# A change to a kernel

A Trainium2 kernel in Tile. Each change is traced through the code before it is run; then its result is given, and at the end why.

## The inputs

From the reference program:

~~~python
D_MODEL = 2048
BATCH = 1
SEQ = 128
DEPTH = 1
DEC_BATCH = 1
DEC_SEQ = 256
PAST_LEN = 128
GRID_W = 64
D_MIX = D_MODEL
D_HY = D_MIX // 2
HY_ORDER = 2
HY_SHORT = 3
HY_BANDS = 16
HY_EMB_DIM = 1 + 2 * HY_BANDS
HY_FILTER_HIDDEN = 64
HY_SIN_FREQ = 1.0
HY_WINDOW_SHIFT = 0.05
HY_DECAY_MIN = 3.07
HY_DECAY_MAX = 15.35
D_GDN = D_MIX - D_HY
GDN_HEADS = 8
GDN_DK = D_GDN // GDN_HEADS
GDN_DV = D_GDN // GDN_HEADS
GDN_SHORT = 3
GDN_CHUNK = 64
W_IN_COLS = 3 * D_HY + 4 * D_GDN + 4 * GDN_HEADS
D_FF = 5632
N_MOD = 9
RMS_EPS = 1e-6
POS_BASE = 10000.0
kernel_name = 'hyena_gdn_macaron_prefix_flow_step'
~~~

The reference program's inputs, by name, type and shape:

~~~text
x_prompt: float32 [1, 128, 2048]
x_sample: float32 [1, 256, 2048]
state_gdn: float32 [1, 1, 2, 8, 128, 128]
c: float32 [1, 2048]
c_ctx: float32 [2048]
ada_w: float32 [1, 2048, 18432]
ada_b: float32 [1, 18432]
norm_pre: float32 [1, 3, 2048]
norm_post: float32 [1, 3, 2048]
ffn_wg: float32 [1, 2, 2048, 5632]
ffn_wu: float32 [1, 2, 2048, 5632]
ffn_wd: float32 [1, 2, 5632, 2048]
w_in: float32 [1, 2048, 7200]
w_out: float32 [1, 2048, 2048]
hy_conv_w: float32 [1, 3, 3072]
hy_f_w1: float32 [1, 33, 64]
hy_f_b1: float32 [1, 64]
hy_f_w2: float32 [1, 64, 64]
hy_f_b2: float32 [1, 64]
hy_f_w3: float32 [1, 64, 4096]
hy_decay: float32 [1, 2, 1024]
hy_bias: float32 [1, 2, 1024]
hy_out_norm: float32 [1, 1024]
gdn_conv_w: float32 [1, 3, 3072]
gdn_a_log: float32 [1, 2, 8]
gdn_dt_bias: float32 [1, 2, 8]
gdn_o_norm: float32 [1, 128]
~~~

## The kernel

This version passes the check below. Parts that the changes do not touch are left out, as marked.

~~~python
import itertools
import math
from contextlib import ExitStack
import ml_dtypes
import numpy as np
import concourse.bass as bass
import concourse.tile as tile
from concourse import mybir
F32 = mybir.dt.float32
F32R = mybir.dt.float32r
BF16 = mybir.dt.bfloat16
AF = mybir.ActivationFunctionType
ALU = mybir.AluOpType
PSUM = bass.MemoryType.PSUM
DRAM = bass.MemoryType.DRAM
P = 128
D = 2048
KT = D // P
NP_ = 128
NS = 256
T = NP_ + NS
FF = 5632
NBLK = FF // 512
NMOD = 9
DH = 1024
HEADS = 8
EPS = 1e-6
GRID_W = 64
BANDS = 16
HID = 64
LEVELS = (2, 4, 8, 16, 32, 64)
SEG = ((0, NP_), (NP_, T))
_IN = ["x_prompt", "x_sample", "state_gdn", "c", "c_ctx", "ada_w", "ada_b", "norm_pre", "norm_post",
# ... lines 34 to 36 left out
_OUT = [(1, NP_, D), (1, NS, D), (1, 1, 2, HEADS, 128, 128)]
def constants():
    f4 = np.float32
    c = {}
    quarter = D // 4
    rows = NS // GRID_W
    r = np.repeat(np.arange(rows, dtype=f4), GRID_W)
    col = np.tile(np.arange(GRID_W, dtype=f4), rows)
    om = (f4(1.0) / np.power(f4(10000.0), np.arange(quarter, dtype=f4) / f4(quarter))).astype(f4)
    ar = (r[:, None] * om[None]).astype(np.float64)
    ac = (col[:, None] * om[None]).astype(np.float64)
    fr = np.concatenate([np.sin(ar), np.cos(ar)], axis=-1)[::GRID_W]
    fc = np.concatenate([np.sin(ac), np.cos(ac)], axis=-1)[:GRID_W]
    c["postok"] = np.concatenate([np.repeat(fr, GRID_W, axis=0), np.tile(fc, (rows, 1))], axis=1).astype(f4)
    by_feature = lambda a: a.T.reshape(8, P, -1).transpose(1, 0, 2).reshape(P, -1)
    c["pos"] = np.concatenate([by_feature(fr), by_feature(fc)], axis=1).astype(f4)
    i = np.arange(P)
    ident = np.eye(P)
    ones = np.ones((P, P))
    c["base"] = np.concatenate([ident, ones], axis=1).astype(f4)
    tri_f = (i[:, None] <= i[None, :]) * 1.0
    tri_b = (i[:, None] >= i[None, :]) * 1.0
    strict_f = (i[:, None] > i[None, :]) * 1.0
    strict_b = (i[:, None] < i[None, :]) * 1.0
    lv = np.zeros((P, len(LEVELS), P))
    for a, n in enumerate(LEVELS):
        blk, half = i // (2 * n), (i // n) % 2
        lv[:, a, :] = (blk[:, None] == blk[None, :]) & (half[:, None] != half[None, :])
    one = np.zeros((P, 2, P))
    one[:, 0, :] = -1.0 * ((i[:, None] % 2 == 0) & (i[None, :] == i[:, None] + 1))
    one[:, 1, :] = -1.0 * ((i[:, None] % 2 == 1) & (i[None, :] == i[:, None] - 1))
    c["tri"] = np.concatenate([tri_f, tri_b, strict_f, strict_b], axis=1).astype(f4)
    c["lv"] = np.concatenate([one.reshape(P, -1), lv.reshape(P, -1)], axis=1).astype(ml_dtypes.bfloat16)
    def dft(n, t, f):
        ang = math.pi * ((t[:, None] * (2 * f[None, :] + 1)) % (4 * n)) / (2 * n)
        fwd = np.concatenate([np.cos(ang), -np.sin(ang)], axis=1)
        return fwd, np.concatenate([np.cos(ang).T, -np.sin(ang).T], axis=1) / n
    fwd, inv = zip(dft(NP_, i, i), dft(NS, 2 * i, i), dft(NS, 2 * i + 1, i))
    c["fwd"] = np.concatenate(fwd, axis=1).astype(f4)
    c["inv"] = np.concatenate(inv, axis=1).astype(f4)
    feats, tt = [], []
    for n, part in ((NP_, np.arange(NP_)), (NS, np.arange(0, NS, 2)), (NS, np.arange(1, NS, 2))):
        idx = part.astype(f4)
        t = idx / f4(n - 1)
        bands = np.arange(1, BANDS + 1, dtype=f4)
        ang = (f4(2.0 * math.pi / n) * idx[:, None] * bands[None, :]).astype(f4).astype(np.float64)
        feats.append(np.concatenate([t[:, None], np.cos(ang), np.sin(ang)], axis=-1).T)
        tt.append(t)
    c["feats"] = np.concatenate(feats, axis=1).astype(f4)
    c["tneg"] = -np.stack(tt, axis=1).astype(f4)
    return c
class Builder:
    def __init__(self, ctx, tc, ins, outs):
        self.ctx, self.tc, self.nc = ctx, tc, tc.nc
        self.I, self.O = ins, outs
        self.side, self.rate, self.credit, self.gate, self.gd, self.hold = None, 0.0, 0.0, [], {}, None
    def pool(self, stack, name, bufs=1, **kw):
        return stack.enter_context(self.tc.tile_pool(name=name, bufs=bufs, **kw))
    def aux(self, name="aux"):
        return self.psa.tile([P, 512], F32, tag="aux", name=name)
    def acc(self):
        return self.psm.tile([P, T], F32, tag="mm", name="mm")
    def split(self, hi, lo, src, eng=None):
        self.nc.scalar.copy(out=hi, in_=src)
        return (eng or self.nc.vector).tensor_tensor(out=lo, in0=src, in1=hi, op=ALU.subtract)
    def unit(self, src, cols=256, spare=None):
        nk = src.shape[0] // P
        self.credit += self.rate
        while self.credit >= 1.0 and self.side is not None:
            self.credit -= 1.0
            if next(self.side, self) is self:
                self.side = None
        raw = self.wp.tile([P, 4, 256], F32, tag="raw", name="raw", bufs=3)
        if spare is None:
            hi = self.wp.tile([P, 4, 256], F32R, tag="hi", name="hi", bufs=3)
            lo = self.wp.tile([P, 4, 256], F32R, tag="lo", name="lo", bufs=3)
        else:
            hi, lo = (spare.tile([P, 4, 256], F32R, tag="aw", name=n, bufs=2) for n in ("hi", "lo"))
        if cols > 256:
            raw, hi, lo = (a.rearrange("p k n -> p (k n)").rearrange("p (k n) -> p k n", n=cols) for a in (raw, hi, lo))
        with ExitStack() as st:
            for i in self.gate:
                st.enter_context(self.tc.issue_after(i))
            if self.hold is not None:
                if self.hold[0] <= 0:
                    st.enter_context(self.tc.issue_after(self.hold[1]))
                self.hold[0] -= 1
            self.nc.sync.dma_start(out=raw[:, :nk, :cols], in_=src.rearrange("(k p) n -> p k n", p=P))
            self.split(hi[:, :nk, :cols], lo[:, :nk, :cols], raw[:, :nk, :cols])
        return hi, lo
    def mm3(self, out, w, k, c, xh, xl, first, last):
        hi, lo = w
        t = self.nc.tensor
        t.matmul(out, hi[:, k, c], xh, start=first, stop=False)
        t.matmul(out, hi[:, k, c], xl, start=False, stop=False)
        t.matmul(out, lo[:, k, c], xh, start=False, stop=last)
    def proj(self, mats, xh, xl, order=(0, 1, 2, 3)):
        mats = [(m + (256,))[:3] for m in mats]
        res = [[self.acc() for _ in range(max(1, m[2] // P))] for m in mats]
        for a, kg in enumerate(order):
            us = [self.unit(w[kg * 512:kg * 512 + 512, c0:c0 + n], n) for w, c0, n in mats]
            for k in range(4):
                kk = kg * 4 + k
                for pts, u, m in zip(res, us, mats):
                    for n, pt in enumerate(pts):
                        wd = min(P, m[2])
                        self.mm3(pt[:wd], u, k, slice(n * P, n * P + wd), xh[:, kk], xl[:, kk],
                                 a == 0 and k == 0, a == len(order) - 1 and k == 3)
        return res
    def setup(self):
        nc, I = self.nc, self.I
        cst = self.cst
        base = cst.tile([P, 256], F32, name="base")
        nc.scalar.dma_start(out=base, in_=I["base"])
        self.ident, self.ones = base[:, 0:P], base[:, P:2 * P]
        small = cst.tile([P, 4], F32, name="small")
        nc.vector.memset(small[:, 0:1], 2.0 ** -16)
# ... lines 154 to 156 left out
        self.pick = cst.tile([P, 2, 32], F32, name="pick")
        nc.gpsimd.memset(self.pick, 0.0)
        for v in range(2):
            nc.gpsimd.memset(self.pick[:, v, v:v + 1], 1.0)
        mh = cst.tile([P, 16], F32, name="mh")
        nc.vector.memset(mh, -0.5)
        self.mhalf = mh
        rows = [("c", I["c"].rearrange("b (r p) -> (b r) p", p=P), KT),
                ("cc", I["c_ctx"].rearrange("(r p) -> r p", p=P), KT),
                ("adab", I["ada_b"].rearrange("l (r p) -> (l r) p", p=P), 144),
# ... lines 167 to 172 left out
                ("gconv", I["gdn_conv_w"].rearrange("l j (r p) -> (l j r) p", p=P), 72)]
        tot, n0 = sum(n for _, _, n in rows), 2 * KT
        starts = [0] + list(range(n0, tot, P)) + [tot]
        vec = cst.tile([P, tot], F32, name="vec")
        rt = self.early(len(starts) - 1, P)
        self.vec = {}
        loads = []
# ... lines 180 to 193 left out
        def vectors(g):
            a, b = starts[g], starts[g + 1]
            pt = self.aux()
            nc.tensor.transpose(pt[:, :b - a], rt[:b - a, g, :], self.ident[:b - a, :b - a])
            nc.vector.tensor_copy(out=vec[:, a:b], in_=pt[:, :b - a])
        vectors(0)
        cs = cst.tile([P, KT, 32], F32, name="cs")
# ... lines 201 to 204 left out
        self.modT = cst.tile([P, NMOD, 2, KT], F32, name="modT")
# ... lines 206 to 217 left out
    def load_x(self, x):
        nc, I = self.nc, self.I
        rows = NS // GRID_W
        xt = self.big.tile([P, 3, D], F32, tag="b24", name="xtok")
# ... lines 222 to 227 left out
        pr = po[:, :8 * rows].rearrange("p (k r) -> p k r", k=8)
# ... lines 229 to 246 left out
    def first_mods(self, pool, x, hh, hl, work):
        nc = self.nc
        w = self.I["ada_w"][0][:, :2 * D].rearrange("r (m c) -> r m c", m=2)
        ab = pool.tile([P, 2, KT], F32, name="ab0")
# ... lines 251 to 253 left out
        for g in range(2):
            pa = self.psm.tile([P, 512], F32, tag="mm", name="ada")
            for kt in range(KT):
                aw = pool.tile([P, 2, DH], F32, tag="aw", name="aw", bufs=3)
# ... lines 258 to 282 left out
    def ada(self, m, pool, after=None):
        nc = self.nc
        w = self.I["ada_w"]
        acc = pool.tile([P, 2, D], F32, tag="acc", name="acc", bufs=1)
        for kt in range(KT):
            for hf in range(2):
                aw = pool.tile([P, DH], F32, tag="aw", name="aw", bufs=2)
# ... lines 290 to 306 left out
        sb = pool.tile([P, DH], F32, tag="aw", name="asb", bufs=2)[:, :512]
        nc.scalar.copy(out=sb, in_=pa)
        pt = self.aux()
# ... lines 310 to 317 left out
    def tokens(self, pool):
        nc, I = self.nc, self.I
        self.xt = self.big.tile([P, 3, D], F32, tag="b24", name="xt")
# ... lines 321 to 324 left out
        for t in (1, 2):
            for hf in range(2):
                c = slice(hf * DH, hf * DH + DH)
                e = pool.tile([P, DH], F32, tag="aw", name="pos", bufs=2)
# ... lines 329 to 331 left out
    def gate_rows(self, i):
        nc = self.nc
        pg = self.gp.tile([P, 2, KT], F32, tag="pg", name="pg", bufs=1)
        for v in range(2):
            nc.vector.tensor_tensor(out=pg[:, v], in0=self.modT[:, 3 * i + 2, v], in1=self.vec["post"][:, i * KT:i * KT + KT],
                                    op=ALU.mult)
        pt = self.aux()
        nc.tensor.transpose(pt[:2 * KT, :P], pg.rearrange("p v k -> p (v k)"), self.ident)
        sb = self.gp.tile([2 * KT, P], F32, tag="pgr", name="pgr", bufs=1)
        nc.scalar.copy(out=sb, in_=pt[:2 * KT, :P])
        self.gd[i] = self.dram.tile([2, KT, P], F32, name=f"gate{i}")
        nc.gpsimd.dma_start(out=self.gd[i].rearrange("v k f -> (v k) f"), in_=sb)
    def gate_load(self, i, pool):
        grow = pool.tile([P, 2, D], F32, tag="acc", name="grow", bufs=1)
        self.nc.gpsimd.dma_start(out=grow, in_=self.gd[i].rearrange("v k f -> v (k f)").partition_broadcast(P))
        return grow
    def drain_side(self):
        while self.side is not None:
            if next(self.side, self) is self:
                self.side = None
    def rms(self, pool, get, n, const, ring):
# ... lines 353 to 359 left out
        sb = ring()
        nc.vector.tensor_copy(out=sb, in_=ps[:, :T])
        pt = self.aux("tok")
        for t in range(3):
            nc.tensor.matmul(pt[:, t:t + 1], sb[:, t * P:t * P + P], const, start=True, stop=True)
        r = pool.tile([P, 2, 3], F32, tag="r6", name="r6", bufs=1)
# ... lines 366 to 368 left out
    def coef(self, pool, i):
        ab = pool.tile([P, 2, KT], F32, tag="ab", name="ab", bufs=2)
        g = self.vec["pre"][:, i * KT:i * KT + KT]
        for v in range(2):
            self.nc.vector.scalar_tensor_tensor(out=ab[:, v], in0=self.modT[:, 3 * i + 1, v], scalar=1.0, in1=g,
                                                op0=ALU.add, op1=ALU.mult)
        return ab
    def modulate(self, pool, i, k, ab, x, rb, hh, hl, eng=None):
        nc = self.nc
        h = pool.tile([P, T], F32, tag="h", name="h", bufs=3)
        nc.vector.tensor_tensor(out=h, in0=x[:, k], in1=rb[:, :T], op=ALU.mult)
        for v, (a, b) in enumerate(SEG):
            nc.scalar.activation(out=h[:, a:b], in_=h[:, a:b], func=AF.Identity,
                                 bias=self.modT[:, 3 * i, v, k:k + 1], scale=ab[:, v, k:k + 1])
        return self.split(hh[:, k], hl[:, k], h, eng)
    def operands(self):
        return (self.big.tile([P, KT, T], F32R, tag="b24", name="hh"),
                self.big.tile([P, KT, T], F32R, tag="b24", name="hl"))
    def spread(self, r):
        rb = self.aux("rb")
        for t in range(3):
            self.nc.tensor.matmul(rb[:, t * P:t * P + P], r[:, t:t + 1].to_broadcast([P, P]), self.ident, start=True, stop=True)
        return rb
    def norm_start(self, i, x, y, grow, hh=None, hl=None):
        nc = self.nc
        ss = self.gp.tile([P, 3, 3, 5], F32, tag="ss", name="ss", bufs=1)
        nc.vector.memset(ss, 0.0)
        nc.vector.memset(ss[:, :, 0, 4:5], D * EPS)
        self.f = dict(i=i, x=x, y=y, grow=grow, hh=hh, hl=hl, ss=ss, r={}, late=[], early=2 if i == 1 else 1)
        if hh is not None:
            self.f["ab"] = self.coef(self.gp, i)
    def post(self, t, q, src):
# ... lines 401 to 403 left out
        junk = self.gp.tile([P, 512], F32, tag="junk", name="junk", bufs=1)
        nc.scalar.activation(out=junk, in_=src, func=AF.Square, accum_out=ss[:, 0, q:q + 1])
        nc.vector.tensor_tensor(out=y, in0=src, in1=f["grow"][:, min(t, 1), c], op=ALU.mult)
        if f["hh"] is not None:
            junk = self.gp.tile([P, 512], F32, tag="junk", name="junk", bufs=1)
            nc.scalar.activation(out=junk, in_=y, func=AF.Square, accum_out=ss[:, 2, q:q + 1])
            junk = self.gp.tile([P, 512], F32, tag="sx", name="junk", bufs=1)
            nc.vector.scalar_tensor_tensor(out=junk, in0=y, scalar=2.0, in1=f["x"][:, t, c], op0=ALU.mult, op1=ALU.mult,
                                           accum_out=ss[:, 1, q:q + 1])
    def factors(self, t):
        nc, f = self.nc, self.f
        st = nc.vector.scalar_tensor_tensor
        r = self.gp.tile([P, 5], F32, tag="r5", name="r5", bufs=3)
# ... lines 417 to 425 left out
    def chunk(self, q, t):
# ... lines 427 to 429 left out
        c, ts = slice(q * 512, q * 512 + 512), slice(t * P, t * P + P)
# ... lines 431 to 433 left out
        pt = self.aux()
        for k in range(4):
            nc.tensor.transpose(pt[:, k * P:k * P + P], y[:, k * P:k * P + P], self.ident)
        h = self.gp.tile([P, 4, P], F32, tag="h", name="h", bufs=3)
        first, last, late = (q, t) == (0, 2), (q, t) == (3, 2), q == 0 and t < 2
# ... lines 439 to 483 left out
    def by_token(self, steps, finish, spare=None):
        pts = [self.psm.tile([P, 512], F32, tag="mm", name="mt") for t in range(3)]
# ... lines 486 to 506 left out
    def ffn(self, l, x, hh, hl, ada, last=False):
        nc = self.nc
        wg, wu, wd = (self.I[n][0, l] for n in ("ffn_wg", "ffn_wu", "ffn_wd"))
        yacc = self.big.tile([P, 3, D], F32, tag="b24", name="yacc")
        def down(js, gs):
            end = js[-1] == NBLK - 1
            for db in range(4):
# ... lines 514 to 516 left out
                def finish(t, pt):
                    y = yacc[:, t, c]
                    if end:
                        new = self.gp.tile([P, 512], F32, tag="ysum", name="ysum", bufs=2)
                        nc.vector.tensor_tensor(out=new, in0=pt, in1=y, op=ALU.add)
                        self.post(t, db, new)
                        if db == 3:
                            self.done(t)
                    elif js[0] == 0:
                        nc.vector.tensor_copy(out=y, in_=pt)
                    else:
                        nc.vector.tensor_tensor(out=y, in0=pt, in1=y, op=ALU.add)
                self.by_token(steps, finish, ada if end and db == 3 else None)
        def up_gate(j):
            gh = self.gp.tile([P, 4, T], F32R, tag="gh", name="gh", bufs=2)
            gl = self.gp.tile([P, 4, T], F32R, tag="gl", name="gl", bufs=2)
            for pp in range(2):
# ... lines 534 to 540 left out
                for n in range(2):
                    i = pp * 2 + n
                    sg = self.sg.tile([P, T], F32, tag="sg", name="sg", bufs=2)
                    nc.scalar.activation(out=sg, in_=pg[n], func=AF.Silu)
                    gt = self.sg.tile([P, T], F32, tag="gt", name="gt", bufs=2)
# ... lines 546 to 561 left out
        return hh, hl
    def sine(self, out, x, bias):
        nc = self.nc
        n = x.shape[0]
# ... lines 566 to 578 left out
    def filters(self, pool, loads):
# ... lines 580 to 590 left out
        tn = pool.tile([P, 3], F32, tag="tn", name="tn")
        nc.scalar.dma_start(out=tn, in_=I["tneg"])
        def last_layer(o, half):
            w3 = pool.tile([P, 2, 512], F32, tag="w3", name="w3", bufs=1)
            c0 = o * DH + half * 512
            for r in range(2):
                nc.gpsimd.dma_start(out=w3[r * HID:r * HID + HID],
                                    in_=I["hy_f_w3"][0].rearrange("h (d c) -> h d c", d=2)[:, :, c0:c0 + 512])
            return w3
        turns = [(o, half) for o in range(2) for half in range(2)]
        w3 = last_layer(*turns[0])
        slot = self.big.tile([P, 6, 2, 512], F32, tag="b24", name="slot")
# ... lines 603 to 609 left out
        h2 = pool.tile([P, T], F32, tag="h2", name="h2")
# ... lines 611 to 616 left out
        ha = pool.tile([P, T], F32R, tag="ha", name="ha")
        hb = pool.tile([P, T], F32R, tag="hb", name="hb")
        nc.scalar.copy(out=ha, in_=h2)
# ... lines 620 to 624 left out
        self.nrm = cst.tile([P, 2, 2, 8], F32, name="nrm")
        self.spec = self.dram.tile([2, 4, P, 3, 2, 256], F32, name="spec")
        tt = nc.vector.tensor_tensor
        for i, (o, half) in enumerate(turns):
            cs = slice(half * 512, half * 512 + 512)
            wf = pool.tile([P, 2, 512], F32R, tag="wf", name="wf", bufs=1)
# ... lines 631 to 635 left out
            ab = pool.tile([P, 3, 512], F32, tag="fab", name="fab", bufs=1)
            hsd = []
            for t in range(3):
                win = pool.tile([P, 512], F32, tag="win", name="win", bufs=2)
                nc.scalar.activation(out=win, in_=dec[:, o, cs], func=AF.Exp, scale=tn[:, t:t + 1])
                hf = []
                for d in range(2):
# ... lines 643 to 646 left out
                    h = pool.tile([P, 512], F32, tag=f"fh{d}", name="fh", bufs=1)
# ... lines 648 to 660 left out
            for j in range(4):
                js = slice(j * P, j * P + P)
                nc.tensor.matmul(pn[:, j:j + 1], ab[:, 0, js], self.ones[:, :1], start=True, stop=True)
                for t in (1, 2):
                    nc.tensor.matmul(pn[:, 4 + j:5 + j], ab[:, t, js], self.ones[:, :1], start=t == 1, stop=t == 2)
            nc.vector.reciprocal(out=self.nrm[:, o, :, half * 4:half * 4 + 4], in_=pn[:, :8].rearrange("p (g c) -> p g c", g=2))
            def put(slot, ev):
                for qq in range(2):
                    nc.scalar.dma_start(out=self.spec[o, half * 2 + qq, :, slot], in_=ev[:, :, qq * 256:qq * 256 + 256])
            ev = pool.tile([P, 2, 512], F32, tag="fev", name="fev", bufs=2)
            for e in range(2):
                pt = self.aux()
                nc.tensor.matmul(pt, fwd[:, 0, e * P:e * P + P], hsd[0][:, e], start=True, stop=True)
                nc.scalar.copy(out=ev[:, e], in_=pt)
            put(2, ev)
            yield
            lo, hi = (pool.tile([P, 2, 512], F32, tag="fev", name="fev", bufs=2) for _ in range(2))
            for e in range(2):
                pp = [self.aux(), self.aux()]
                for k in range(2):
                    nc.tensor.matmul(pp[k], fwd[:, 1 + k, e * P:e * P + P], hsd[1 + k][:, e], start=True, stop=True)
                nc.scalar.copy(out=lo[:, e], in_=pp[0])
                x, y = (pp[1], lo[:, e]) if e else (lo[:, e], pp[1])
                tt(out=hi[:, e], in0=x, in1=y, op=ALU.subtract)
                tt(out=lo[:, e], in0=lo[:, e], in1=pp[1], op=ALU.add)
            put(0, lo)
            put(1, hi)
            yield
    def conv3(self, u, pt, w):
        nc = self.nc
        nc.scalar.activation(out=u, in_=pt, func=AF.Identity, scale=w(1))
        for a, b in SEG:
            nc.vector.scalar_tensor_tensor(out=u[:, a + 1:b], in0=pt[:, a:b - 1], scalar=w(0), in1=u[:, a + 1:b],
                                           op0=ALU.mult, op1=ALU.add)
            nc.vector.scalar_tensor_tensor(out=u[:, a:b - 1], in0=pt[:, a + 1:b], scalar=w(2), in1=u[:, a:b - 1],
                                           op0=ALU.mult, op1=ALU.add)
    def gates(self, pl, pt):
        nc, I = self.nc, self.I
        sb = pl.tile([32, T], F32, tag="gsb", name="gsb")
        nc.scalar.copy(out=sb, in_=pt[:32, :])
        ta = self.aux()
        for t in range(3):
            nc.tensor.transpose(ta[:, t * 32:t * 32 + 32], sb[:, t * P:t * P + P], self.ident[:32, :32])
        v = ta[:, :96].rearrange("p (t d a h) -> p t d a h", t=3, d=2, a=2)
        prm = pl.tile([P, 2, 2, HEADS], F32, tag="gprm", name="gprm")
        nc.sync.dma_start(out=prm[:, 0], in_=I["gdn_a_log"][0].partition_broadcast(P))
        nc.sync.dma_start(out=prm[:, 1], in_=I["gdn_dt_bias"][0].partition_broadcast(P))
        nc.scalar.activation(out=prm[:, 0], in_=prm[:, 0], func=AF.Exp)
        mk = lambda nm: pl.tile([P, 2, 3, HEADS], F32, tag=nm, name=nm)
        x, e, s, s2, g, beta = (mk(n) for n in ("gx", "ge", "gs", "gs2", "gg", "gbeta"))
        tt, ts, st = nc.vector.tensor_tensor, nc.vector.tensor_scalar, nc.vector.scalar_tensor_tensor
        for d in range(2):
            tt(out=x[:, d], in0=v[:, :, d, 0, :], in1=prm[:, 1, d:d + 1, :].to_broadcast([P, 3, HEADS]), op=ALU.add)
            ts(out=beta[:, d], in0=v[:, :, d, 1, :], scalar1=-80.0, scalar2=None, op0=ALU.max)
        nc.scalar.activation(out=beta, in_=beta, func=AF.Exp, scale=-1.0)
        ts(out=beta, in0=beta, scalar1=1.0, scalar2=None, op0=ALU.add)
        nc.vector.reciprocal(out=beta, in_=beta)
        nc.scalar.activation(out=e, in_=x, func=AF.Abs)
        ts(out=e, in0=e, scalar1=80.0, scalar2=None, op0=ALU.min)
        nc.scalar.activation(out=e, in_=e, func=AF.Exp, scale=-1.0)
        ts(out=s, in0=e, scalar1=2.0, scalar2=None, op0=ALU.add)
        nc.vector.reciprocal(out=s, in_=s)
        tt(out=s, in0=s, in1=e, op=ALU.mult)
        tt(out=s2, in0=s, in1=s, op=ALU.mult)
        ts(out=e, in0=s2, scalar1=2.0 / 17.0, scalar2=2.0 / 15.0, op0=ALU.mult, op1=ALU.add)
        for n in (13, 11, 9, 7, 5, 3, 1):
            tt(out=e, in0=e, in1=s2, op=ALU.mult)
            ts(out=e, in0=e, scalar1=2.0 / n, scalar2=None, op0=ALU.add)
        tt(out=e, in0=e, in1=s, op=ALU.mult)
        st(out=g, in0=x, scalar=0.0, in1=e, op0=ALU.max, op1=ALU.add)
        for d in range(2):
            st(out=g[:, d], in0=g[:, d], scalar=-1.0, in1=prm[:, 0, d:d + 1, :].to_broadcast([P, 3, HEADS]),
               op0=ALU.mult, op1=ALU.mult)
        pc = self.aux()
        for d in range(2):
            gd = g[:, d].rearrange("p t h -> p (t h)")
            nc.tensor.matmul(pc[:, d * 24:d * 24 + 24], self.tri[d], gd, start=True, stop=True)
        nc.tensor.matmul(pc[:, 48:96], self.ones, g.rearrange("p d t h -> p (d t h)"), start=True, stop=True)
        flat = lambda a: a.rearrange("p d t h -> p (d t h)")
        egc, egl, ekd = (mk(n) for n in ("egc", "egl", "ekd"))
        cp = mk("gcp")
        nc.vector.tensor_copy(out=flat(cp), in_=pc[:, 0:48])
        tt(out=flat(ekd), in0=pc[:, 48:96], in1=flat(cp), op=ALU.subtract)
        nc.scalar.activation(out=flat(egc), in_=pc[:, 0:48], func=AF.Exp)
        nc.scalar.activation(out=flat(egl), in_=pc[:, 48:96], func=AF.Exp)
        nc.scalar.activation(out=ekd, in_=ekd, func=AF.Exp)
        negc = mk("negc")
        ts(out=negc, in0=egc, scalar1=-1.0, scalar2=None, op0=ALU.mult)
        self.gates_of = dict(g=g, beta=beta, egc=egc, egl=egl, ekd=ekd, negc=negc)
    def gdn_pair(self, pl, p, hh, hl, out):
        nc, I = self.nc, self.I
        tt, ts, st = nc.vector.tensor_tensor, nc.vector.tensor_scalar, nc.vector.scalar_tensor_tensor
        mm = nc.tensor.matmul
        win = I["w_in"][0]
        gcv = self.vec["gconv"]
        if p == 0:
            self.gbuf = self.big.tile([P, 2, 8, T], F32, tag="b24", name="gbuf")
        gb = self.gbuf[:, p % 2]
        qkv = gb[:, 0:4].rearrange("p (i h) t -> p i h t", i=2)
        ktok = gb[:, 4:6].rearrange("p a (b k) -> p (a b) k", k=P).rearrange("p (t h) k -> p t h k", t=3)
        vtok = gb[:, 6:8].rearrange("p a (b k) -> p (a b) k", k=P).rearrange("p (t h) k -> p t h k", t=3)
        vT = pl.tile([P, 2, T], F32, tag="vT", name="vT", bufs=1)
        for i in range(3):
            pts, = self.proj([(win, 3 * DH + i * DH + p * 256)], hh, hl)
            for n in range(2):
                u = qkv[:, i, n] if i < 2 else vT[:, n]
                tile_i = i * 8 + p * 2 + n
                self.conv3(u, pts[n], lambda j: gcv[:, j * 24 + tile_i:j * 24 + tile_i + 1])
                th = pl.tile([P, T], F32, tag="th", name="th", bufs=2)
                nc.scalar.activation(out=th, in_=u, func=AF.Tanh)
                st(out=u, in0=th, scalar=1.0, in1=u, op0=ALU.add, op1=ALU.mult)
            if i == 0:
                yield
            if i != 1:
                continue
            pn = self.aux("pn")
            for m in range(4):
                sq = pl.tile([P, T], F32, tag="th", name="gsq", bufs=2)
                nc.scalar.activation(out=sq, in_=qkv[:, m // 2, m % 2], func=AF.Square)
                mm(pn[32 * m:32 * m + 32, :T], self.ones[:, :32], sq, start=True, stop=True)
            sq = pl.tile([P, T], F32, tag="th", name="gsq", bufs=2)
            nc.scalar.copy(out=sq, in_=pn[:, :T])
            for t in range(3):
                nc.tensor.transpose(pn[:, t * P:t * P + P], sq[:, t * P:t * P + P], self.ident)
            nk = pl.tile([P, 2, 3, 2], F32, tag="nk", name="nk", bufs=2)
            rk = pl.tile([P, 2, 3, 2], F32, tag="rk", name="rk", bufs=2)
            fl = lambda a: a.rearrange("p i t h -> p (i t h)")
            ts(out=nk, in0=pn[:, :T].rearrange("p (t i n c) -> p i t n c", t=3, i=2, n=2)[:, :, :, :, 0], scalar1=EPS, scalar2=None, op0=ALU.add)
            nc.gpsimd.tensor_tensor(out=fl(rk), in0=fl(nk), in1=self.mhalf[:, :12], op=ALU.pow)
            tt(out=nk, in0=nk, in1=rk, op=ALU.mult)
            sqk = nk[:, 1]
            hs = slice(2 * p, 2 * p + 2)
            g = {k: v[:, :, :, hs] for k, v in self.gates_of.items()}
            sc = pl.tile([P, 3, 2, 3, 2], F32, tag="sc", name="sc", bufs=2)
            cj, bk, kd_s = sc[:, 0], sc[:, 1], sc[:, 2]
            for d in range(2):
                tt(out=bk[:, d], in0=g["beta"][:, d], in1=rk[:, 1], op=ALU.mult)
                tt(out=cj[:, d], in0=bk[:, d], in1=rk[:, 1], op=ALU.mult)
                tt(out=kd_s[:, d], in0=g["ekd"][:, d], in1=rk[:, 1], op=ALU.mult)
            yield
        for i, dst in ((1, ktok), (2, vtok)):
            for n in range(2):
                pt = self.aux()
                for t in range(3):
                    nc.tensor.transpose(pt[:, t * P:t * P + P], (qkv[:, 1, n] if i == 1 else vT[:, n])[:, t * P:t * P + P],
                                        self.ident)
                src = pt[:, :T].rearrange("p (t k) -> p t k", t=3)
                if i == 1:
                    nc.scalar.copy(out=dst[:, :, n], in_=src)
                else:
                    tt(out=dst[:, :, n], in0=src, in1=sqk[:, :, n:n + 1].to_broadcast([P, 3, P]), op=ALU.mult)
        out.update(p=p, qkv=qkv, ktok=ktok, vtok=vtok, g=g, cj=cj, bk=bk, kd_s=kd_s, rk=rk, hs=hs)
        yield
    def gdn_scan(self, pl, c, ymix):
        nc, I = self.nc, self.I
        tt, ts, st = nc.vector.tensor_tensor, nc.vector.tensor_scalar, nc.vector.scalar_tensor_tensor
        mm = nc.tensor.matmul
        p, qkv, ktok, vtok, g, cj, bk, kd_s, rk, hs = (
            c[k] for k in ("p", "qkv", "ktok", "vtok", "g", "cj", "bk", "kd_s", "rk", "hs"))
        dts, att = self.gdn_inverse(pl, qkv, g, cj, rk)
        def vnew(t_of, rhs):
            pv = self.aux("pv")
            for d in range(2):
                for h in range(2):
                    u = d * 2 + h
                    mm(pv[:, u * P:u * P + P], dts[t_of(d)][:, u], rhs(d, h), start=True, stop=True)
            vn = pl.tile([P, 4, P], F32, tag="vn", name="vn", bufs=2)
            for d in range(2):
                tt(out=vn[:, 2 * d:2 * d + 2], in0=pv[:, d * 256:d * 256 + 256].rearrange("p (h v) -> p h v", h=2),
                   in1=bk[:, d, t_of(d)].unsqueeze(2).to_broadcast([P, 2, P]), op=ALU.mult)
            return vn
        def state(t_of, vn, old):
            kd = pl.tile([P, 4, P], F32, tag="kd", name="kd", bufs=1)
# ... lines 834 to 837 left out
            for u in range(4):
                mm(pS[:, u * P:u * P + P], kd[:, u], vn[:, u], start=True, stop=True)
            S = pl.tile([P, 4, P], F32, tag="S", name="S", bufs=2)
            if old is None:
                nc.scalar.copy(out=S, in_=pS.rearrange("p (u v) -> p u v", u=4))
            else:
                for d in range(2):
                    for h in range(2):
                        u = d * 2 + h
                        st(out=S[:, u], in0=old[:, u], scalar=g["egl"][:, d, t_of(d), h:h + 1], in1=pS[:, u * P:u * P + P],
                           op0=ALU.mult, op1=ALU.add)
            return S
        osum = pl.tile([P, 3, 2, P], F32, tag="osum", name="osum", bufs=2)
        z0 = lambda d: 0
        vn = vnew(z0, lambda d, h: vtok[:, 0, h])
        po = self.aux("po")
        for h in range(2):
            for d in range(2):
                mm(po[:, h * P:h * P + P], att[0][:, d * 2 + h], vn[:, d * 2 + h], start=d == 0, stop=d == 1)
        nc.scalar.copy(out=osum[:, 0], in_=po[:, :256].rearrange("p (h v) -> p h v", h=2))
        S = state(z0, vn, None)
        for d in range(2):
            nc.gpsimd.dma_start(out=self.O[2][0, 0, d, hs].rearrange("h k v -> k h v"), in_=S[:, 2 * d:2 * d + 2])
        S = pl.tile([P, 4, P], F32, tag="S", name="S", bufs=2)
        for d in range(2):
            nc.gpsimd.dma_start(out=S[:, 2 * d:2 * d + 2], in_=I["state_gdn"][0, 0, d, hs].rearrange("h k v -> k h v"))
        for step in range(2):
# ... lines 865 to 872 left out
            v2 = pl.tile([P, 4, P], F32, tag="kd", name="v2", bufs=1)
            qs = pl.tile([P, 4, P], F32, tag="qs", name="qs", bufs=1)
# ... lines 875 to 893 left out
            if step == 0:
                S = state(t_of, vn, S)
        def finish():
            ss = pl.tile([P, 3, 3, 2], F32, tag="ss", name="ss", bufs=2)
            rq, ssum, fac = ss[:, 0], ss[:, 1], ss[:, 2]
            ts(out=rq, in0=rk[:, 0], scalar1=P ** -0.5, scalar2=None, op0=ALU.mult)
            for t in range(3):
                for h in range(2):
                    junk = pl.tile([P, P], F32, tag="junk", name="junk", bufs=1)
                    nc.scalar.activation(out=junk, in_=osum[:, t, h], func=AF.Square, accum_out=ssum[:, t, h:h + 1])
            tt(out=fac, in0=rq, in1=rq, op=ALU.mult)
            tt(out=fac, in0=fac, in1=ssum, op=ALU.mult)
            ts(out=fac, in0=fac, scalar1=1.0 / P, scalar2=EPS, op0=ALU.mult, op1=ALU.add)
            f6 = lambda a: a.rearrange("p t h -> p (t h)")
            nc.gpsimd.tensor_tensor(out=f6(fac), in0=f6(fac), in1=self.mhalf[:, :6], op=ALU.pow)
            tt(out=fac, in0=fac, in1=rq, op=ALU.mult)
            tt(out=osum, in0=osum, in1=fac.unsqueeze(3).to_broadcast([P, 3, 2, P]), op=ALU.mult)
            for h in range(2):
                pt = self.aux()
                for t in range(3):
                    nc.tensor.transpose(pt[:, t * P:t * P + P], osum[:, t, h], self.ident)
                y = ymix[:, 2 * p + h]
                st(out=y, in0=pt[:, :T], scalar=self.vec["onorm"], in1=y, op0=ALU.mult, op1=ALU.mult)
        return finish
    def gdn_gate(self, pl, p, hh, hl, ymix):
        nc = self.nc
        z, = self.proj([(self.I["w_in"][0], 6 * DH + p * 256)], hh, hl)
        for n in range(2):
            zs = pl.tile([P, T], F32, tag="th", name="zs", bufs=2)
            nc.scalar.activation(out=zs, in_=z[n], func=AF.Tanh, scale=0.5)
            nc.vector.scalar_tensor_tensor(out=ymix[:, 2 * p + n], in0=zs, scalar=1.0, in1=z[n], op0=ALU.add, op1=ALU.mult)
    def gdn_inverse(self, pl, qkv, g, cj, rk):
        nc = self.nc
        mm = nc.tensor.matmul
        tt, ts, st = nc.vector.tensor_tensor, nc.vector.tensor_scalar, nc.vector.scalar_tensor_tensor
        ats, atts, dts, dms, ps = [], [], [], [], []
        for t in range(3):
            tok = slice(t * P, t * P + P)
            pe = self.aux("pe")
            gm = pl.tile([P, 4, P], F32, tag="gm", name="gm", bufs=1)
            for d in range(2):
                for h in range(2):
                    u = d * 2 + h
                    ts(out=gm[:, u], in0=self.strict[d], scalar1=g["g"][:, d, t, h:h + 1], scalar2=None, op0=ALU.mult)
                    mm(pe[:, u * P:u * P + P], gm[:, u], self.tri[d], start=True, stop=True)
            et = pl.tile([P, 4, P], F32, tag="et", name="et", bufs=1)
            nc.scalar.activation(out=et, in_=pe.rearrange("p (u i) -> p u i", u=4), func=AF.Exp)
            for d in range(2):
                sgn = 1 if d == 0 else -1
                nc.gpsimd.affine_select(out=et[:, 2 * d:2 * d + 2], in_=et[:, 2 * d:2 * d + 2], pattern=[[0, 2], [sgn, P]],
                                        compare_op=ALU.is_ge, fill=0.0, base=0, channel_multiplier=-sgn)
            pg = self.aux("pg")
            for h in range(2):
                mm(pg[:, h * 256:h * 256 + 256], qkv[:, 1, h, tok], qkv[:, 0:2, h, tok], start=True, stop=True)
            at, ao, att = self.ring["at"](), self.ring["zc"](), self.ring["att"]()
            for d in range(2):
                for h in range(2):
                    u = d * 2 + h
                    st(out=(ao if d else at)[:, h], in0=pg[:, h * 256 + P:h * 256 + 256], scalar=cj[:, d, t, h:h + 1],
                       in1=et[:, u], op0=ALU.mult, op1=ALU.mult)
                    st(out=att[:, u], in0=pg[:, h * 256:h * 256 + P], scalar=rk[:, 1, t, h:h + 1], in1=et[:, u],
                       op0=ALU.mult, op1=ALU.mult)
            tt(out=at, in0=at, in1=ao, op=ALU.add)
            dt, dm = self.ring["dt"](), self.ring["dm"]()
            for d in range(2):
                tt(out=dt[:, 2 * d:2 * d + 2], in0=at, in1=self.one[:, d:d + 1].to_broadcast([P, 2, P]), op=ALU.mult)
            nc.gpsimd.tensor_tensor(out=dt, in0=dt, in1=self.ident.unsqueeze(1).to_broadcast([P, 4, P]), op=ALU.add)
            for lst, x in ((ats, at), (atts, att), (dts, dt), (dms, dm)):
                lst.append(x)
        ps = []
        for t in range(3):
            pt = self.aux("pb")
            for u in range(4):
                nc.tensor.transpose(pt[:, u * P:u * P + P], dts[t][:, u], self.ident)
            nc.scalar.copy(out=dms[t], in_=pt.rearrange("p (u i) -> p u i", u=4))
            ps.append([pt[:, c:c + 2 * P].rearrange("p (h i) -> p h i", h=2) for c in (0, 2 * P)])
        def mix(x, s, swap, h=None):
            o, n, step = x.offset, P // s // 2, s + 2 * P
            if swap:
                o, step = o + 2 * P, s - 2 * P
            if h is None:
                n *= 2
            else:
                o += h * P
            return bass.AP(x.tensor, o, [list(x.ap[0]), [2 * s, n], [step, 2], [1, s]])
        def blocks(x, s):
            return x.rearrange("p h (b k s) -> p (h b) k s", k=2, s=s)
# ... lines 981 to 1005 left out
        self.last = last.ins
        return dts, atts
    def long_conv(self, pl, u, o, q):
        nc = self.nc
        mm = nc.tensor.matmul
        tt, st = nc.vector.tensor_tensor, nc.vector.scalar_tensor_tensor
        sp = pl.tile([P, 3, 2, 256], F32, tag="sp", name="sp", bufs=1)
        nc.sync.dma_start(out=sp, in_=self.spec[o, q])
        tok = pl.tile([P, 3, 256], F32, tag="tok", name="tok", bufs=2)
# ... lines 1015 to 1024 left out
        pts = []
# ... lines 1026 to 1031 left out
        nc.scalar.copy(out=uf[:, 0], in_=pe)
        nc.scalar.copy(out=uf[:, 2], in_=pts[2])
# ... lines 1034 to 1036 left out
        w = pl.tile([P, 3, 256], F32, tag="w", name="w", bufs=1)
# ... lines 1038 to 1058 left out
    def hyena(self, pl, gt, hh, hl, ymix, x, xd):
# ... lines 1060 to 1062 left out
        cv = pl.tile([P, 2, 3, 2 * P], F32, tag="cv", name="cv")
# ... lines 1064 to 1068 left out
        self.hbuf = self.big.tile([P, 2, 2, 3, 2, 256], F32, tag="b24", name="hbuf")
        self.turn = 0
        cur = {}
        def part(i, q, pts=None):
            if pts is None:
                pts, = self.proj([(win, i * DH + q * 256)], hh, hl)
            u = pl.tile([P, 2, T], F32, tag=f"hx{min(i, 1)}", name="hx", bufs=3)
# ... lines 1076 to 1091 left out
        _, rb = self.rms(pl, lambda k: ymix[:, k], 8, self.c_dh, lambda: pl.tile([P, T], F32, tag="sq", name="sq", bufs=5))
# ... lines 1093 to 1096 left out
    def run(self):
        nc, tc, ctx, I = self.nc, self.tc, self.ctx, self.I
        self.cst = self.pool(ctx, "cst")
        self.wp = self.pool(ctx, "wp")
        self.dram = self.pool(ctx, "dram", space=DRAM)
        self.big = self.pool(ctx, "big", bufs=4)
        x = self.big.tile([P, KT, T], F32, tag="b24", name="x")
        xd = self.dram.tile([P, 3, D], F32, name="xd")
        y = None
        gst = ExitStack()
        with ExitStack() as st:
# ... lines 1108 to 1111 left out
            with ExitStack() as s2:
                sp = self.pool(s2, "start")
                tmp = self.big.tile([P, KT * T], F32, tag="b24", name="early")
                used = [0]
                def early(*shape):
                    n = math.prod(shape)
                    used[0] += n
                    a = tmp[:, used[0] - n:used[0]]
                    return a if len(shape) == 1 else a.rearrange("p (a b) -> p a b", a=shape[0])
                self.early = early
                setup = self.setup()
# ... lines 1123 to 1126 left out
                def tokens():
                    next(setup)
                    yield
                    for _ in load:
                        yield
                    self.xx, r = self.rms(self.cst, lambda k: x[:, k], KT, self.c_d,
                                          itertools.cycle([early(T) for _ in range(3)]).__next__)
                    rb = early(T)
                    nc.vector.tensor_copy(out=rb, in_=r[:, :T])
                    nc.vector.tensor_scalar(out=self.xx, in0=self.xx, scalar1=float(D), scalar2=None, op0=ALU.mult)
                    yield rb
# ... lines 1138 to 1145 left out
                def rest():
                    yield from self.tokens(ap)
                    for m in range(2, NMOD - 1):
                        yield from self.ada(m, ap)
                self.side, self.rate, self.credit = rest(), (7 + 32.0 * 6) / 230.0, 0.0
                hh, hl = self.ffn(0, lambda: self.xt, hh, hl, ap)
                self.rate = 0.0
            s1.close()
            gt = self.pool(gst, "gtab")
            tab = gt.tile([P, 4 * P], F32, name="tab")
            nc.sync.dma_start(out=tab, in_=I["tri"])
            self.tri = [tab[:, 0:P], tab[:, P:2 * P]]
            self.strict = [tab[:, 2 * P:3 * P], tab[:, 3 * P:4 * P]]
            lv = gt.tile([P, 2 + len(LEVELS), P], BF16, name="lv")
            nc.sync.dma_start(out=lv, in_=I["lv"].rearrange("p (a c) -> p a c", c=P))
            self.one, self.lv = lv[:, 0:2], lv[:, 2:]
            ymix = self.big.tile([P, KT, T], F32, tag="b24", name="ymix")
            with ExitStack() as s2:
                self.hyena(self.pool(s2, "hy"), gt, hh, hl, ymix, self.xt, xd)
            yd = self.dram.tile([P, 8, T], F32, name="yd")
            for k in range(8):
                nc.gpsimd.dma_start(out=yd[:, k], in_=ymix[:, k])
        with ExitStack() as st:
            self.psm = self.pool(st, "psm2", bufs=4, space=PSUM)
            self.psa = self.pool(st, "psa2", bufs=4, space=PSUM)
            with ExitStack() as s2:
                s2.enter_context(gst)
                pl = self.pool(s2, "gdn")
                yg = self.big.tile([P, KT, T], F32, tag="b24", name="yg")
                more = yg[:, 8:].rearrange("p a (b c) -> p (a b) c", c=P).rearrange("p (n u) c -> p n u c", u=4)
                self.ring = {}
                for i, (nm, u, n, extra) in enumerate((("at", 2, 3, 0), ("dm", 4, 2, 1), ("dt", 4, 4, 2), ("att", 4, 4, 2),
                                                       ("zc", 2, 3, 0), ("up", 2, 3, 0))):
                    own = pl.tile([P, n, u, P], F32, tag=nm, name=nm)
# ... lines 1180 to 1185 left out
                def gate(p):
                    self.gdn_gate(pl, p, hh, hl, yg)
                    ends[p]()
# ... lines 1189 to 1200 left out
                yh = self.big.tile([P, KT, T], F32R, tag="b24", name="yh")
                yl = self.big.tile([P, KT, T], F32R, tag="b24", name="yl")
# ... lines 1203 to 1213 left out
            yo = self.big.tile([P, 3, D], F32, tag="b24", name="yo")
            x = self.big.tile([P, 3, D], F32, tag="b24", name="x")
# ... lines 1216 to 1222 left out
                def finish(t, pt):
                    if db == 1:
                        self.post(t, 0, yo[:, t, :512])
                    self.post(t, db, pt)
                    if db == 3:
                        self.done(t)
# ... lines 1229 to 1231 left out
def program(tc, ins, outs):
    with ExitStack() as ctx:
        Builder(ctx, tc, ins, outs).run()
def kernel(**inputs):
# ... lines 1236 to 1241 left out
    for name, a in given.items():
        a = np.ascontiguousarray(a)
        arrays[f"in_{name}_dram"] = a
        ins[name] = nc.dram_tensor(f"in_{name}_dram", a.shape, mybir.dt.from_np(a.dtype), kind="ExternalInput").ap()
    for i, shape in enumerate(_OUT):
        outs.append(nc.dram_tensor(f"out_{i}_dram", shape, F32, kind="ExternalOutput").ap())
# ... lines 1248 to 1252 left out
~~~

## The check

Each version is built for the chip and then run in the instruction-level simulator with its race detector on. The run must end, and the outputs must be finite and agree with the reference within bounds. A version can fail by a data race, a semaphore race, a deadlock, NaN or inf, wrong values, a read of memory that it has not written, or a refusal by the build. The simulator fills memory that was never written with NaN and refuses most reads of bytes that still belong to an earlier tile. Tile gives a tile its slot at its first write; tiles of one tag take their slots in the order in which the code first writes them, while other ready work may be reordered; a deadlock over slots is found when the kernel is built.

## Change 1, to the kernel above

~~~diff
--- before.py
+++ after.py
@@ -56,8 +56,6 @@
     c["base"] = np.concatenate([ident, ones], axis=1).astype(f4)
     tri_f = (i[:, None] <= i[None, :]) * 1.0
     tri_b = (i[:, None] >= i[None, :]) * 1.0
-    strict_f = (i[:, None] > i[None, :]) * 1.0
-    strict_b = (i[:, None] < i[None, :]) * 1.0
     lv = np.zeros((P, len(LEVELS), P))
     for a, n in enumerate(LEVELS):
         blk, half = i // (2 * n), (i // n) % 2
@@ -65,7 +63,7 @@
     one = np.zeros((P, 2, P))
     one[:, 0, :] = -1.0 * ((i[:, None] % 2 == 0) & (i[None, :] == i[:, None] + 1))
     one[:, 1, :] = -1.0 * ((i[:, None] % 2 == 1) & (i[None, :] == i[:, None] - 1))
-    c["tri"] = np.concatenate([tri_f, tri_b, strict_f, strict_b], axis=1).astype(f4)
+    c["tri"] = np.concatenate([tri_f, tri_b], axis=1).astype(f4)
     c["lv"] = np.concatenate([one.reshape(P, -1), lv.reshape(P, -1)], axis=1).astype(ml_dtypes.bfloat16)
     def dft(n, t, f):
         ang = math.pi * ((t[:, None] * (2 * f[None, :] + 1)) % (4 * n)) / (2 * n)
@@ -109,9 +107,12 @@
         raw = self.wp.tile([P, 4, 256], F32, tag="raw", name="raw", bufs=3)
         if spare is None:
             hi = self.wp.tile([P, 4, 256], F32R, tag="hi", name="hi", bufs=3)
-            lo = self.wp.tile([P, 4, 256], F32R, tag="lo", name="lo", bufs=3)
+            lo = self.wp.tile([P, 4, 256], F32R, tag="lo", name="lo", bufs=3) if cols != 32 else None
         else:
             hi, lo = (spare.tile([P, 4, 256], F32R, tag="aw", name=n, bufs=2) for n in ("hi", "lo"))
+        if cols == 32:
+            hi = hi.rearrange("p k n -> p (k n)").rearrange("p (k n) -> p k n", n=64)
+            pair, hi, lo = hi, hi[:, :, :32], hi[:, :, 32:]
         if cols > 256:
             raw, hi, lo = (a.rearrange("p k n -> p (k n)").rearrange("p (k n) -> p k n", n=cols) for a in (raw, hi, lo))
         with ExitStack() as st:
@@ -123,7 +124,7 @@
                 self.hold[0] -= 1
             self.nc.sync.dma_start(out=raw[:, :nk, :cols], in_=src.rearrange("(k p) n -> p k n", p=P))
             self.split(hi[:, :nk, :cols], lo[:, :nk, :cols], raw[:, :nk, :cols])
-        return hi, lo
+        return (pair[:, :, :64], None) if cols == 32 else (hi, lo)
     def mm3(self, out, w, k, c, xh, xl, first, last):
         hi, lo = w
         t = self.nc.tensor
@@ -138,10 +139,13 @@
             for k in range(4):
                 kk = kg * 4 + k
                 for pts, u, m in zip(res, us, mats):
+                    first, last = a == 0 and k == 0, a == len(order) - 1 and k == 3
+                    if u[1] is None:
+                        self.nc.tensor.matmul(pts[0][:64], u[0][:, k], xh[:, kk], start=first, stop=False)
+                        self.nc.tensor.matmul(pts[0][:64], u[0][:, k], xl[:, kk], start=False, stop=last)
+                        continue
                     for n, pt in enumerate(pts):
-                        wd = min(P, m[2])
-                        self.mm3(pt[:wd], u, k, slice(n * P, n * P + wd), xh[:, kk], xl[:, kk],
-                                 a == 0 and k == 0, a == len(order) - 1 and k == 3)
+                        self.mm3(pt, u, k, slice(n * P, n * P + P), xh[:, kk], xl[:, kk], first, last)
         return res
     def setup(self):
         nc, I = self.nc, self.I
@@ -696,11 +700,13 @@
                                            op0=ALU.mult, op1=ALU.add)
     def gates(self, pl, pt):
         nc, I = self.nc, self.I
-        sb = pl.tile([32, T], F32, tag="gsb", name="gsb")
-        nc.scalar.copy(out=sb, in_=pt[:32, :])
+        sb = pl.tile([64, T], F32, tag="gsb", name="gsb")
+        nc.scalar.copy(out=sb, in_=pt[:64, :])
+        both = pl.tile([64, 32], F32, tag="both", name="both")
+        nc.vector.tensor_tensor(out=both, in0=self.ident[:64, :32], in1=self.ident[:64, 32:64], op=ALU.add)
         ta = self.aux()
         for t in range(3):
-            nc.tensor.transpose(ta[:, t * 32:t * 32 + 32], sb[:, t * P:t * P + P], self.ident[:32, :32])
+            nc.tensor.matmul(ta[:, t * 32:t * 32 + 32], sb[:, t * P:t * P + P], both, start=True, stop=True)
         v = ta[:, :96].rearrange("p (t d a h) -> p t d a h", t=3, d=2, a=2)
         prm = pl.tile([P, 2, 2, HEADS], F32, tag="gprm", name="gprm")
         nc.sync.dma_start(out=prm[:, 0], in_=I["gdn_a_log"][0].partition_broadcast(P))
@@ -746,7 +752,16 @@
         nc.scalar.activation(out=ekd, in_=ekd, func=AF.Exp)
         negc = mk("negc")
         ts(out=negc, in0=egc, scalar1=-1.0, scalar2=None, op0=ALU.mult)
-        self.gates_of = dict(g=g, beta=beta, egc=egc, egl=egl, ekd=ekd, negc=negc)
+        ngc = mk("ngc")
+        ts(out=ngc, in0=cp, scalar1=-1.0, scalar2=None, op0=ALU.mult)
+        pr = self.aux()
+        nc.tensor.transpose(pr[:48, :P], flat(cp), self.ident)
+        rows = pl.tile([48, P], F32, tag="grows", name="grows")
+        nc.scalar.copy(out=rows, in_=pr[:48, :P])
+        gc = self.dram.tile([48, P], F32, name="gc")
+        nc.gpsimd.dma_start(out=gc, in_=rows)
+        self.gc = gc.rearrange("(d t h) i -> t d h i", d=2, t=3)
+        self.gates_of = dict(beta=beta, egc=egc, egl=egl, ekd=ekd, negc=negc, ngc=ngc)
     def gdn_pair(self, pl, p, hh, hl, out):
         nc, I = self.nc, self.I
         tt, ts, st = nc.vector.tensor_tensor, nc.vector.tensor_scalar, nc.vector.scalar_tensor_tensor
@@ -817,7 +832,7 @@
         mm = nc.tensor.matmul
         p, qkv, ktok, vtok, g, cj, bk, kd_s, rk, hs = (
             c[k] for k in ("p", "qkv", "ktok", "vtok", "g", "cj", "bk", "kd_s", "rk", "hs"))
-        dts, att = self.gdn_inverse(pl, qkv, g, cj, rk)
+        dts, att = self.gdn_inverse(pl, p, qkv, g, cj, rk)
         def vnew(t_of, rhs):
             pv = self.aux("pv")
             for d in range(2):
@@ -922,22 +937,21 @@
             zs = pl.tile([P, T], F32, tag="th", name="zs", bufs=2)
             nc.scalar.activation(out=zs, in_=z[n], func=AF.Tanh, scale=0.5)
             nc.vector.scalar_tensor_tensor(out=ymix[:, 2 * p + n], in0=zs, scalar=1.0, in1=z[n], op0=ALU.add, op1=ALU.mult)
-    def gdn_inverse(self, pl, qkv, g, cj, rk):
+    def gdn_inverse(self, pl, p, qkv, g, cj, rk):
         nc = self.nc
         mm = nc.tensor.matmul
         tt, ts, st = nc.vector.tensor_tensor, nc.vector.tensor_scalar, nc.vector.scalar_tensor_tensor
         ats, atts, dts, dms, ps = [], [], [], [], []
         for t in range(3):
             tok = slice(t * P, t * P + P)
-            pe = self.aux("pe")
-            gm = pl.tile([P, 4, P], F32, tag="gm", name="gm", bufs=1)
+            et = pl.tile([P, 4, P], F32, tag="et", name="et", bufs=3)
+            for d in range(2):
+                nc.gpsimd.dma_start(out=et[:, 2 * d:2 * d + 2], in_=self.gc[t, d, 2 * p:2 * p + 2].partition_broadcast(P))
             for d in range(2):
                 for h in range(2):
                     u = d * 2 + h
-                    ts(out=gm[:, u], in0=self.strict[d], scalar1=g["g"][:, d, t, h:h + 1], scalar2=None, op0=ALU.mult)
-                    mm(pe[:, u * P:u * P + P], gm[:, u], self.tri[d], start=True, stop=True)
-            et = pl.tile([P, 4, P], F32, tag="et", name="et", bufs=1)
-            nc.scalar.activation(out=et, in_=pe.rearrange("p (u i) -> p u i", u=4), func=AF.Exp)
+                    ts(out=et[:, u], in0=et[:, u], scalar1=g["ngc"][:, d, t, h:h + 1], scalar2=0.0, op0=ALU.add, op1=ALU.min)
+            nc.scalar.activation(out=et, in_=et, func=AF.Exp)
             for d in range(2):
                 sgn = 1 if d == 0 else -1
                 nc.gpsimd.affine_select(out=et[:, 2 * d:2 * d + 2], in_=et[:, 2 * d:2 * d + 2], pattern=[[0, 2], [sgn, P]],
@@ -1152,10 +1166,9 @@
                 self.rate = 0.0
             s1.close()
             gt = self.pool(gst, "gtab")
-            tab = gt.tile([P, 4 * P], F32, name="tab")
+            tab = gt.tile([P, 2 * P], F32, name="tab")
             nc.sync.dma_start(out=tab, in_=I["tri"])
             self.tri = [tab[:, 0:P], tab[:, P:2 * P]]
-            self.strict = [tab[:, 2 * P:3 * P], tab[:, 3 * P:4 * P]]
             lv = gt.tile([P, 2 + len(LEVELS), P], BF16, name="lv")
             nc.sync.dma_start(out=lv, in_=I["lv"].rearrange("p (a c) -> p a c", c=P))
             self.one, self.lv = lv[:, 0:2], lv[:, 2:]
~~~

### Trace

1. Hunks in order.
- `constants`: `strict_f`, `strict_b` go; `c["tri"]` becomes [128, 256].
- `unit`: for `cols == 32` no `lo` tile; tag `hi` is viewed as [P, 16, 64], `hi` in columns 0:32, `lo` in 32:64; returns `(pair, None)`.
- `proj`: two matmuls per k into `pts[0][:64]` (PSUM tag `mm`); the other path drops `wd`.
- `gates`, head: `sb` [64, T], new `both` [64, 32], three transposes become matmuls into `ta`.
- `gates`, tail: new `ngc`, `pr` (tag `aux`), `rows` [48, P], DRAM `gc`; key `g` leaves `gates_of`.
- `gdn_scan`, `gdn_inverse`: `p` passed; `pe` and `gm` go; `et` gets `bufs=3`, filled by DMA, then add/min, then Exp in place.
- `run`: `tab` [P, 256]; `self.strict` goes.

2. Constants. `tab` is `2 * P` wide, `I["tri"]` is 256 wide, and `self.tri` takes 0:128 and 128:256. The only printed reader of `self.strict` is the removed `ts`. Shapes agree.

3. `unit` with `cols == 32`. The [P, 4, 256] tile holds 1024 elements, so `n=64` gives [P, 16, 64]. `proj` passes 512 rows, `nk` = 4. `split` writes `hi[:, :4, :32]` with `scalar.copy` and `lo[:, :4, :32]` with the subtract, which reads `hi`. Together they cover elements 0..255 of each row: k=0 0..63, k=3 192..255. Does the matmul read anything unwritten? `u[0][:, k]` for k in 0..3 is `pair[:, k, :64]`, exactly those elements. Both halves are still written as F32R by the same engines. `raw[:, :4, :32]` is untouched. One `hi` slot per unit, none of `lo`, so slot demand falls.

4. `proj`. `res` has `max(1, 32 // 128)` = 1 tile for this matrix. The stationary operand is [128, 64], the output `pts[0][:64]`, [64, 384], inside one bank. Rows 0..31 receive hi·(xh+xl), rows 32..63 lo·(xh+xl). Over 4 groups × 4 k there are 32 matmuls; only a=0, k=0, the first, has `start=True`, and only a=3, k=3, the second, has `stop=True`. The Trainium skill, "PSUM — Partial Sum Buffer", states that a first matmul clears the bits over the bank on the quadrants it writes; here quadrants 0 and 1, both written by every matmul. The sum of the halves is the old three terms plus the small lo·xl term. The other path assumes widths that are multiples of 128; printed callers use 256. The call that passes width 32 is in left-out lines.

5. `gates`, head. `both[r, j] = ident[r, j] + ident[r, 32+j]`: 1 at r=j and at r=32+j. Both inputs start at partition 0, so one quadrant. `matmul(ta[:, t*32:t*32+32], sb[:, t*P:t*P+P], both)` has stationary [64, 128], moving [64, 32], output [128, 32], giving `sb[j, tok] + sb[32+j, tok]`. That is the transposed sum of the halves. t=0, 1, 2 write columns 0:32, 32:64, 64:96, each `start=True, stop=True`; a later start clears bits, not data, and nothing accumulates. `sb` copies `pt[:64]`, all written in step 4. `v` keeps its layout.

6. `gates`, tail. `cp` is written whole by `tensor_copy(out=flat(cp), in_=pc[:, 0:48])` before `ngc` and the transpose read it. The transpose of [128, 48] with the 128 identity lands in `pr[:48, :P]`, the same form as `pt[:2 * KT, :P]` with input partitions 128. `pr` is the third `aux` tile in `gates`; `ta` and `pc` have all their readers written earlier in the code and none depends on `pr`, so no slot cycle forms. The DMA goes from SBUF `rows`, not PSUM. Column index of `flat(cp)` is d·24 + t·8 + h, and `"(d t h) i -> t d h i", d=2, t=3` gives h=8: row 0 is (0,0,0), row 35 is d=1, t=1, h=3, row 47 is (1,2,7). Consistent.

7. Lifetime of `gc`. `self.dram` is opened on `ctx` and lives to the end. `ngc` sits in the same `pl` as `egc` and the rest. Does anything still read `g["g"]`? The printed reader was the removed `ts`; `gdn_pair` slices every value `[:, :, :, hs]`, so `g["ngc"][:, d, t, h:h+1]` is head 2p+h. Parts of `gdn_scan` and `gdn_inverse` are left out.

8. The `et` load. For p=0, t=0, d=0 the source is rows 0..1; p=1, t=1, d=1 rows 34..35; p=3, t=2, d=1 rows 46..47. Each is [2, 128], broadcast to [P, 2, 128] into `et[:, 2d:2d+2]`. The two DMAs fill all four u, and u = 2d+h matches. The Trainium skill, "DMA: Bandwidth & Descriptors", warns that a shared queue does not order a DMA read behind a DMA write, and allows a repeating source. The order here comes from Tile's read-after-write tracking on the pool tile `gc`, since `self.gc` is a view of it. F32 to F32, no cast. That page also notes the outermost dim sets the engine count; 128 partitions lead.

9. Values. Old: `pe[m, n] = Σ_j strict[j, m]·g[j]·tri[j, n]`. For d=0 that is the sum over m < j ≤ n, which equals cum[n] − cum[m] for n ≥ m, with `cp[i] = Σ_{j≤i} g[j]` from `matmul(pc, self.tri[d], gd)`, and 0 otherwise. For d=1, the sum over n ≤ j < m equals cum_b[n] − cum_b[m] for n ≤ m. New: `et[m, n] = min(cp[n] + ngc[m], 0)`. As g ≤ 0, the difference is ≤ 0 on the kept triangle, exactly 0 on the diagonal because `ngc` is the negated `cp` and an fp32 transpose moves values. Off the triangle the difference is positive and could overflow Exp; `op1=ALU.min` with 0.0 makes it exp(0) = 1, as before, and `affine_select` fills 0. No inf arises. Rounding is new: subtracting two cumulative sums of size S errs by about S·6e-8, plus the matmul's rounding; for S of some hundreds that is about 1e-5 relative in `et`. The bounds are not printed.

10. Legality and neighbours. The `ts` has an SBUF tensor, an SBUF pointer scalar and an immediate, all from partition 0. The in-place Exp on ScalarE reads exactly what it writes. On GpSimd the new DMAs sit before `affine_select`, which waits for Exp, which waits for `ts`, which waits for the DMAs: a chain, not a cycle. With three slots, t=0, 1, 2 take one each; the next pair's t=0 waits for the `st` readers of the first `et`, written earlier in the code. Removing `pe` frees an `aux` user, and its waits guarded only `gm` and `pe`.

11. Space. `et` grows from 2048 to 6144 bytes per partition, `gm` frees 2048, `tab` frees 1024. New: `both` 128, `ngc` 192, `rows` 512; `gsb` stays 1536. Net about +1.9 KiB if all pools overlap. The total cannot be formed, as the pool that `gates` uses and other tiles are left out.

12. Weighing. No printed line gives a certain fault. The possible ones, in order met: SBUF overflow at build (step 11), then rounding beyond the bounds (step 9). The riskiest new access is the broadcast read of `gc` behind its GpSimd write, closed by `gc = self.dram.tile([48, P], F32, name="gc")` making it a tracked tile; overflow is closed by `op1=ALU.min`. The version is expected to pass.

Verdict before the run: it passes the check (chance of passing: 80 in 100).

### Result

The version passed the check. It also gave the right result on a Trainium2 chip.

## Why change 1 passed

A near version produced NaN or inf:

~~~text
NonfiniteError: dt.float32@et_13860_set+384:[[512, 128], [1, 128]]_acted has 120 nonfinite elements, 0.732421875%
~~~

From that version to this one:

~~~diff
--- before.py
+++ after.py
@@ -951,5 +951,6 @@
                 for h in range(2):
                     u = d * 2 + h
-                    nc.scalar.activation(out=et[:, u], in_=et[:, u], func=AF.Exp, bias=g["ngc"][:, d, t, h:h + 1])
+                    ts(out=et[:, u], in0=et[:, u], scalar1=g["ngc"][:, d, t, h:h + 1], scalar2=0.0, op0=ALU.add, op1=ALU.min)
+            nc.scalar.activation(out=et, in_=et, func=AF.Exp)
             for d in range(2):
                 sgn = 1 if d == 0 else -1
~~~

The most fragile place is the decay matrix `et`. The old code built it with `strict` and `tri` matmuls, which gave 0 off the kept triangle. The new code forms `cp[n] - cp[m]` for every pair. Since `g` ≤ 0, that difference is ≤ 0 on the kept triangle and positive on the other side, where it grows with the summed decay.

The rule comes from the code and the message: `affine_select` masks only after Exp, so the argument must be bounded before Exp, and the check fails on inf met on the way. The line `ts(out=et[:, u], ..., scalar2=0.0, op0=ALU.add, op1=ALU.min)` clamps the argument to 0, so Exp gives 1 there and the select then writes 0.

The near version fed `ngc` as `bias` straight into Exp. Its message names `et` at offset 384 with pattern `[[512, 128], [1, 128]]`: u = 3, so d = 1, h = 1. 120 of 128 × 128 = 16384 elements is 0.732421875%. These are likely the pairs farthest off the triangle; the message gives no positions. The select would likely have overwritten them on a chip; not run.

The passing version's right result on the chip also covers the DRAM round trip through `gc` for that run.

The trace in hindsight. The forecast held, and step 9 decided it: it found the positive differences off the triangle and named `op1=ALU.min` as what stops the overflow, which the near run confirms. Step 11's listed figures sum to 1856 bytes, about 1.8 KiB, not 1.9 KiB.

The result settles the SBUF space left open in step 11 and the rounding doubt in step 9, and shows no leftover reader of `g["g"]`.

Steps 4 and 7 rested on left-out lines: the width-32 call and the rest of `gdn_scan` and `gdn_inverse`. Step 9's size of S was a guess. Step 12 called the `gc` read the riskiest new access and named the overflow, closed by the clamp, after it; the near version, without the clamp, broke at the overflow.

To carry over. When a masked sum before Exp is replaced by a difference of cumulative sums, with the mask applied after Exp, check the sign and size of the argument on the side to be masked, and look for a clamp ahead of the Exp.
